# A change to a kernel

A Trainium2 kernel in raw Bass. Each change is traced through the code before it is run; then its result is given, and at the end why.

## The inputs

From the reference program:

~~~python
D_MODEL = 1024
BATCH = 1
SEQ = 256
DEPTH = 2
N_MIXERS = 2
CONV_WIDTH = 3
ATTN_GROUPS = ((128, 1), (512, 4), (2048, 16))
N_GROUPS = len(ATTN_GROUPS)
HEADS_PER_GROUP = 5
HEAD_DIM = 64
ATTN_WIDTH = N_GROUPS * HEADS_PER_GROUP * HEAD_DIM
ROPE_THETA = 10000.0
D_FF = 2816
N_EXPERTS = 8
TOP_K = 2
D_FF_EXPERT = 2816
RMS_EPS = 1e-6
N_EVEN = (DEPTH + 1) // 2
N_ODD = DEPTH // 2
GRID_W = 64
NA_HEADS = 4
SW_HEADS = 6
SW_KV_HEADS = 2
AX_HEADS = 6
AX_KV_HEADS = 2
MIX_WIDTH = (NA_HEADS + SW_HEADS + AX_HEADS) * HEAD_DIM
NA_WIN_ROWS = 8
NA_WIN_COLS = 16
SW_RADIUS = 128
BLOCK = 128
T5_BUCKETS = 32
T5_MAX_DIST = 128
FFN_HIDDEN = ((8 * D_MODEL + 3 * 256 - 1) // (3 * 256)) * 256
IN_SPLITS = (NA_HEADS * HEAD_DIM, NA_HEADS * HEAD_DIM, NA_HEADS * HEAD_DIM,
             SW_HEADS * HEAD_DIM, SW_KV_HEADS * HEAD_DIM, SW_KV_HEADS * HEAD_DIM,
             AX_HEADS * HEAD_DIM, AX_KV_HEADS * HEAD_DIM, AX_KV_HEADS * HEAD_DIM)
IN_WIDTH = sum(IN_SPLITS)
def setup_inputs(seed=0):
    out = dict(first_inputs(seed))
    for name, value in second_inputs(seed + 1).items():
        if name != "x":
            out[name + "_2"] = value
    return out
def setup_inputs(seed=0):
    import zlib
    import numpy as np
    out = dict(_drawn_inputs(seed))
    spreads = {}
    factors = {'g_attn_2': 8.0,
     'rpb_na_2': 5.952,
     'sink_sw_2': 8.0,
     't5_table_2': 7.857,
     'gq_ax_2': 8.0,
     'gk_ax_2': 8.0,
     'g_group_2': 8.0,
     'g_ffn_2': 8.0,
     'g_final_2': 5.45}
    for name, (base, spread) in spreads.items():
        noise = np.random.default_rng([zlib.crc32(name.encode()), seed]).standard_normal(out[name].shape)
        drawn = base * np.exp(spread * noise) if base else spread * noise
        out[name] = __import__('jax').numpy.asarray(drawn.astype(out[name].dtype))
    for name, factor in factors.items():
        out[name] = (out[name] * factor).astype(out[name].dtype)
    return out
~~~

## The kernel

This version passes the check below. Parts that the changes do not touch are left out, as marked.

~~~python
import math
from contextlib import ExitStack
import concourse.bass as bass
import numpy as np
from concourse import mybir
F32 = mybir.dt.float32
F32R = mybir.dt.float32r
I32 = mybir.dt.int32
U32 = mybir.dt.uint32
ALU = mybir.AluOpType
ACT = mybir.ActivationFunctionType
AXX = mybir.AxisListType.X
P = 128
S = 256
T = S // P
D = 1024
DC = D // P
F = 2816
FW = 256
STEPS = F // FW
FK = FW // P
E = 8
# ... lines 23 to 34 left out
REL = 2 * S - 1
UNIT = 1024
R = 11
H = 3
AHEAD = H
KR = 96
# ... lines 41 to 69 stand in the diff
        order += [(m, False, k, third) for k in range(DC) for third in range(2)]
        order += [(m, True, k, 2) for k in range(DC)]
    return order
MOD_ORDER = mod_order()
MOD_IN_CONV = MOD_GATE + MOD_COLS
MOD_OVER_FFN = 4 + (STEPS - 1) * STEP_UNITS - 2 * FK
# ... lines 76 to 112 left out
def build(nc, g, out, ctx):
    def sb(name, shape, dt=F32):
        return ctx.enter_context(nc.sbuf_tensor(name, shape, dt))
    def sem(name):
        return ctx.enter_context(nc.semaphore(name))
    x = sb("x_tokens", [P, T, D])
    xn = sb("x_normed", [P, T, D])
    hTh = sb("hT_high", [P, 10, S], F32R)
    hTl = sb("hT_low", [P, 10, S], F32R)
    table = sb("table", [P, C_W])
    cols = sb("cols", [P, V_ROWS])
# ... lines 124 to 131 stand in the diff
    mod_in = sb("mod_in", [P, MOD_SLOTS, MOD_W])
    raw = sb("raw_units", [P, R, UNIT])
    whi = sb("units_high", [P, H, UNIT], F32R)
    wlo = sb("units_low", [P, H, UNIT], F32R)
    small = sb("small", [P, 128])
    xstat = sb("head_stats", [P, 3, T, H2])
# ... lines 138 to 161 left out
    macc = ex("moe_sum", [P, T, D])
    yh = ex("y_high", [P, D], F32R)
    yl = ex("y_low", [P, D], F32R)
    hot = ex("gather_hot", [P, T, P])
    hotT = ex("scatter_hot", [P, S], F32R)
# ... lines 167 to 169 left out
    now = ex("rank_gate_now", [P, 2, T])
# ... lines 171 to 176 left out
    ps = ctx.enter_context(nc.psum_tensor("ps", [P, 8, 512], F32))
# ... lines 178 to 181 left out
    class Flow:
        def __init__(self, k):
            self.raw_in = [sem(f"raw_in{k}_{i}") for i in range(R)]
            self.hi = sem(f"unit_high{k}")
            self.lo = sem(f"unit_split{k}")
            self.used = sem(f"unit_used{k}")
            self.silu = sem(f"silu_done{k}")
            self.act = sem(f"act_done{k}")
            self.tr = sem(f"actT_in_psum{k}")
            self.ath = sem(f"actT_high{k}")
            self.atl = sem(f"actT_split{k}")
    fa, fb = Flow("A"), Flow("B")
# ... lines 194 to 201 left out
    s_min = [sem(f"mod_in{i}") for i in range(MOD_SLOTS)]
# ... lines 203 to 206 left out
    s_xn, s_htp, s_hth, s_htl = sem("xn_ready"), sem("hT_in_psum"), sem("hT_high_done"), sem("hT_split")
# ... lines 208 to 221 left out
    s_hb, s_hbe = sem("h_back_in_psum"), sem("h_tokens_ready")
    s_lg, s_le, s_lex, s_msk, s_rk, s_flag = (sem(n) for n in (
        "logits_in_psum", "top2_gap", "top2_exp", "route_masks", "ranks_in_psum", "passes_ready"))
# ... lines 225 to 231 stand in the diff
        v = kp(w)
        return lambda n: (v[:, 2 * (n % 4):2 * (n % 4) + 2, (n // 4) * width:(n // 4 + 1) * width], 2, width)
    def rows_source(w, rows=P):
        v = w.rearrange("(k p) n -> p k n", p=rows)
        return lambda n: (v[:, n, :], 1, D)
    def issue_unit(eng, f, n0, k, it, src, rows=P):
        n = n0 + k
        base = n - R + 1
        if not (isinstance(it, int) and base <= 0):
            eng.wait_ge(f.lo, base + FFN_UNITS * it)
        slot = raw[:rows, n % R, :]
        for dst, s in src(slot):
            eng.dma_start(dst, s).then_inc(f.raw_in[n % R], 16)
    def simple(sv, a, width):
        def put(slot):
            return [(slot[:, 0:a * width].rearrange("p (a n) -> p a n", a=a), sv)]
        return put
    def slot_table(kinds):
        seen, outv = [0] * R, []
        for n, loads in enumerate(kinds):
            seen[n % R] += 16 * loads
# ... lines 253 to 276 stand in the diff
        eng.activation(whi[:rows, n % H, 0:width], raw[:rows, n % R, 0:width], ACT.Copy).then_inc(f.hi, 1)
    def split_low(eng, f, n, it=0, rows=P, width=UNIT):
        eng.wait_ge(f.hi, n + 1 + FFN_UNITS * it)
        eng.tensor_tensor(wlo[:rows, n % H, 0:width], raw[:rows, n % R, 0:width],
                          whi[:rows, n % H, 0:width].bitcast(F32), ALU.subtract).then_inc(f.lo, 1)
    def product(pe, dst, ah, al, bh, bl, start, stop, **kw):
# ... lines 283 to 292 stand in the diff
                    return [(v[:, :, 0, :], gv[:, 2 * u:2 * u + 2, j * FW:(j + 1) * FW]),
# ... lines 294 to 301 stand in the diff
        if m < 4:
            w, b = g["mod_w"][m // 2, m % 2], g["mod_b"][m // 2, m % 2:m % 2 + 1]
        else:
            l, s = (m - 4) // 2, (m - 4) % 2
            w = g["w_mod_2"][l][:, s * 3 * D:(s + 1) * 3 * D]
            b = g["b_mod_2"][l:l + 1, s * 3 * D:(s + 1) * 3 * D]
# ... lines 308 to 313 left out
    def _(sp):
        sp.dma_start(table[:, :], g["c_table"]).then_inc(s_table, 16)
        mod_at, gain_gone = [0], []
        def mods(n):
            for q in range(mod_at[0], mod_at[0] + n):
                m, _, k, third = MOD_ORDER[q]
                w = mod_source(m)[0]
                if q >= MOD_SLOTS:
                    sp.wait_ge(s_mused, q - MOD_SLOTS + 1)
                if q >= MOD_BEFORE_SECOND and q % MOD_SLOTS == 0 and not gain_gone:
                    sp.wait_ge(s_fgu, 1)
                    gain_gone.append(q)
                sp.dma_start(mod_in[:, q % MOD_SLOTS, :], w[k * P:(k + 1) * P, third * MOD_W:(third + 1) * MOD_W])\
                    .then_inc(s_min[q % MOD_SLOTS], 16)
            mod_at[0] += n
        def phase(f, n0, count, src, it=0, rows=P, between=0):
            for k in range(count):
                issue_unit(sp, f, n0, k, it, src(k), rows)
                mods(spread(between, min(count, MOD_OVER_FFN), k))
# ... lines 333 to 335 left out
        def rows_of(w, rows=P):
# ... lines 337 to 339 left out
        sp.dma_start(x[:, :, :], g["x"].rearrange("b (t p) d -> p (b t) d", p=P)).then_inc(s_x, 16)
        phase(fa, N_CONV_IN, 24, blocks(g["conv_w_in"][0], 512), between=MOD_IN_CONV)
        phase(fa, N_CONV_OUT, 8, rows_of(g["conv_w_out"][0]))
        phase(fa, N_FFN0, FFN_UNITS, ffn_source(g["ffn_w_gate"][0], g["ffn_w_up"][0], g["ffn_w_down"][0]),
              between=MOD_GATE + MOD_COLS)
        phase(fa, N_QKV1, 24, blocks(g["attn_w_qkv"][0], 480), between=MOD_GATE + MOD_COLS)
        phase(fa, N_WO1, W1 // KR, rows_of(g["attn_w_o"][0], KR), rows=KR)
        mods(MOD_GATE + MOD_COLS)
# ... lines 348 to 365 stand in the diff
        for l in range(2):
            n0 = l * LAYER_UNITS
            phase(fb, n0 + N_IN2, 16, lambda k: blocks(g["w_in_2"][l], 512)(4 * ORDER_IN2[k // 4] + k % 4),
                  between=MOD_GATE)
            phase(fb, n0 + N_WO2, 8, rows_of(g["w_o_2"][l]))
            mods(MOD_COLS)
            phase(fb, n0 + N_FFN2, FFN_UNITS,
                  ffn_source(g["w_gu_2"][l][:, 0:F], g["w_gu_2"][l][:, F:2 * F], g["w_down_2"][l]),
                  between=MOD_GATE + (MOD_COLS if l == 0 else 0))
        sp.wait_ge(s_mused, len(MOD_ORDER))
        sp.dma_start(mod_in[:, 0, :], g["g_final_2"].partition_broadcast(P)).then_inc(s_fg, 16)
        sp.wait_ge(s_res, 9)
        sp.dma_start(out.rearrange("b (t p) d -> p (b t) d", p=P), x[:, :, :]).then_inc(s_store, 16)
        sp.wait_ge(s_store, 16)
    @block.gpsimd
    def _(pool):
        pool.memset(vecs, 0.0).then_inc(s_vz, 1)
        pool.wait_ge(s_vz, 1)
        rows = [(V_NORM, 32, g["norm_g"].rearrange("a b (k p) -> (a b k) p", p=P)),
# ... lines 385 to 392 left out
        for m in range(8):
# ... lines 394 to 396 left out
            pool.memset(mod_acc[:, 0:2 * D], 0.0).then_inc(s_az, 1)
            pool.wait_ge(s_az, m + 1)
            pool.dma_start(mod_acc[0:1, 0:2 * D], bias[:, 0:2 * D]).then_inc(s_bias, 16)
            if m:
                pool.wait_ge(s_gred, m)
            pool.memset(mod_acc[:, 2 * D:3 * D], 0.0).then_inc(s_gz, 1)
            pool.wait_ge(s_gz, m + 1)
            pool.dma_start(mod_acc[0:1, 2 * D:3 * D], bias[:, 2 * D:3 * D]).then_inc(s_gbias, 16)
# ... lines 405 to 410 left out
    HT = lambda s: 8 * s
# ... lines 412 to 432 left out
    def _(pe):
# ... lines 434 to 442 left out
        def sum_cols(m):
            pe.wait_ge(s_mused, mods_done(m, False))
            if m == 0:
                pe.wait_ge(s_cols, 1)
            for c in range(2 * DC):
                last = pe.matmul(ps[:, 7, c:c + 1], mod_acc[:, c * P:(c + 1) * P], ones[:, 0:1], start=True, stop=True)
            last.then_inc(s_mred, 1)
# ... lines 450 to 466 left out
        def conv_in():
            for n in range(24):
# ... lines 469 to 476 left out
                for ci in range(4):
                    bank = 2 * (nb % 2) + ci // 2
# ... lines 479 to 499 left out
        def project_in(f, n0, nblocks, width, s, q0):
            for b in range(nblocks):
# ... lines 502 to 504 left out
                for kpair in range(4):
# ... lines 506 to 517 left out
                    last.then_inc(f.used, 1)
# ... lines 519 to 547 left out
        def attention(a):
# ... lines 549 to 552 left out
            width = QKV2 if second else QKV1
            for i in range(n + 2):
                if i < n:
                    qc, qh, kc, kh, _ = heads[i]
# ... lines 557 to 587 left out
        def y_transposes(a):
# ... lines 589 to 591 left out
            for pair in range(chunks // 2):
                if pair >= 4:
                    pe.wait_ge(s_yTl, 2 * YT0[a] + 2)
                for i in range(2):
                    c = 2 * pair + i
                    for t in range(T):
# ... lines 598 to 618 stand in the diff
                                last = product(pe, ps[:, 4 + t, :],
                                               hTh[:, k, t * P:(t + 1) * P], hTl[:, k, t * P:(t + 1) * P],
                                               whi[:, n % H, kk * 512:(kk + 1) * 512],
# ... lines 622 to 657 stand in the diff
        conv_in()
        pe.wait_ge(s_htl, HT(1))
        sum_gate(0)
# ... lines 661 to 668 stand in the diff
        pe.wait_ge(s_htl, HT(3))
        sum_gate(2)
        sum_cols(3)
# ... lines 672 to 676 left out
        pe.wait_ge(s_htl, HT(4))
# ... lines 678 to 696 left out
        pe.matmul(ps[:, 6, 2 * E:3 * E], ones, m0, start=True, stop=False)
        pe.matmul(ps[:, 6, 2 * E:3 * E], ones, m1, start=False, stop=True).then_inc(s_rk, 1)
        def gather(value):
            pe.wait_ge(s_hot, value)
            for c in range(DC):
                for t in range(T):
# ... lines 703 to 751 stand in the diff
            sum_gate(s)
            pe.wait_ge(s_mga, s + 1)
            qk_transposes(1 + l)
            attention(1 + l)
            y_transposes(1 + l)
# ... lines 757 to 764 stand in the diff
        def link(ins):
            chain[0] += 1
# ... lines 767 to 782 left out
        def mod_gate(m):
# ... lines 784 to 786 left out
            ac.activation(gate_bc[:, :], ps[:, 4:6, :].rearrange("p a b -> p (a b)"), ACT.Copy).then_inc(s_mga, 1)
        def hT_high(s):
            ac.wait_ge(s_mcol, s + 1)
            for c in range(DC):
                ac.wait_ge(s_htp, 4 * s + c // 2 + 1)
                ac.activation(hTh[:, c, :], ps[:, 4 + c // 2, (c % 2) * S:(c % 2 + 1) * S], ACT.Identity,
                              scale=mod_ab[:, s % 2, 0, c:c + 1], bias=mod_ab[:, s % 2, 1, c:c + 1])\
                    .then_inc(s_hth, 1)
# ... lines 795 to 818 stand in the diff
            n, i0 = len(head_list(second)), HEADS_BEFORE[a]
            for i in range(n + 1):
                if i >= 1:
# ... lines 822 to 826 left out
                    ac.activation(probT[:, j % 2, :, :].rearrange("p a b -> p (a b)")[:, 0:w],
                                  ps[:, 6 + j % 2, 0:w], ACT.Copy).then_inc(s_pte, 1)
# ... lines 829 to 842 left out
        def bias_load(a, i):
            l = a - 1
            slot = i % 2
# ... lines 846 to 849 left out
            if i < 4:
                for t in range(T):
                    for r2 in range(2):
# ... lines 853 to 855 left out
                        ac.dma_start(dst, src).then_inc(s_bin[slot], 16)
            else:
                for t in range(T):
                    src = bass.AP(tensor=scratch.tensor, offset=(i - 4) * REL + P * t, ap=[[1, P], [1, S]])
                    ac.dma_start(masks[:, 1 + slot, t, :], src).then_inc(s_bin[slot], 16)
        YP0 = YT0
        def yT_high(a):
            w = KR if a == 0 else P
            chunks = W1 // KR if a == 0 else DC
            for c in range(chunks):
                ac.wait_ge(s_yTp, YP0[a] + c // 2 + 1)
                src = ps[0:w, 4 + (c // 2) % 4, (c % 2) * S:(c % 2 + 1) * S]
                if a == 0:
                    ac.activation(hTh[0:w, c, :], src, ACT.Copy).then_inc(s_yTh, 1)
                else:
                    gcol = V_GG + 8 * (a - 1) + c
                    ac.activation(hTh[0:w, c, :], src, ACT.Copy, scale=cols[:, gcol:gcol + 1]).then_inc(s_yTh, 1)
        ac.dma_start(rwf[:, :, :], g["router_w"][0].rearrange("(k p) e -> p k e", p=P)).then_inc(s_rw, 16)
        ac.wait_ge(s_rw, 16)
        ac.activation(rwh[:, :, :], rwf[:, :, :], ACT.Copy).then_inc(s_rwh, 1)
# ... lines 876 to 882 left out
        for nb in range(6):
# ... lines 884 to 886 left out
            if nb < 4:
                ac.wait_ge(fa.used, N_CONV_IN + 4 * nb + 4)
                for i in range(2):
                    dst = (bT, cT)[nb // 2][:, (nb % 2) * 1024 + i * 512:(nb % 2) * 1024 + (i + 1) * 512]
                    ac.activation(dst, ps[:, 2 * (nb % 2) + i, :], ACT.Copy).then_inc(s_cva, 1)
# ... lines 892 to 894 left out
        ac.wait_ge(fa.used, N_CONV_OUT)
        ac.activation(hTh[:, 0:DC, :].rearrange("p a b -> p (a b)"), cT, ACT.Copy).then_inc(s_cy, 1)
# ... lines 897 to 899 left out
        swiglu(fa, N_FFN0, 0, T, skip=AHEAD, hooks={STEPS: lambda: mod_gate(1)})
# ... lines 901 to 904 left out
        for b in range(6):
# ... lines 906 to 908 left out
            ac.wait_ge(fa.used, N_QKV1 + 4 * b + 4)
            ac.activation(qkv[:, b * 480:(b + 1) * 480], ps[:, 2 * (b % 2), 0:480], ACT.Copy).then_inc(s_qa, 1)
        mod_gate(2)
        for pair in range(8):
# ... lines 913 to 917 left out
            else:
                ac.activation(qkT[:, 2 * pair, :], src[:, 0:S], ACT.Copy)
                ac.activation(qkT[0:HD, 2 * pair + 1, :], src[0:HD, S:2 * S], ACT.Copy).then_inc(s_qte, 1)
# ... lines 921 to 934 left out
        def xe_high(v):
            ac.wait_ge(s_gat, v)
            ac.activation(hTh[:, 0:DC, 0:P], ps[:, 2:4, :].rearrange("p a (c s) -> p (a c) s", c=4), ACT.Copy)\
# ... lines 938 to 963 stand in the diff
            highs(fb, n0 + N_IN2, 0, AHEAD)
            hT_high(s)
# ... lines 966 to 969 left out
            for b in range(4):
# ... lines 971 to 973 left out
                ac.wait_ge(fb.used, n0 + N_IN2 + 4 * b + 4)
                c = ORDER_IN2[b]
                ac.activation(qkv[:, c * 512:(c + 1) * 512], ps[:, 2 * (b % 2), :], ACT.Copy).then_inc(s_qa, 1)
            mod_gate(s)
            for pair in range(7):
                ac.wait_ge(s_qtp, TRANS_BEFORE[1 + l] + pair + 1)
                ac.activation(qkT[:, 2 * pair:2 * pair + 2, :].rearrange("p a b -> p (a b)"),
                              ps[:, 4 + pair % 4, :], ACT.Copy).then_inc(s_qte, 1)
# ... lines 982 to 991 left out
    def _(ve):
# ... lines 993 to 1021 left out
        link(ve.scalar_tensor_tensor(out=sin_a, in0=rope_k[:, :, :], scalar=-c1, in1=cos_a, op0=ALU.mult, op1=ALU.add))
        link(ve.scalar_tensor_tensor(out=sin_a, in0=rope_k[:, :, :], scalar=-c2, in1=sin_a, op0=ALU.mult, op1=ALU.add))
        link(ve.scalar_tensor_tensor(out=sin_a, in0=rope_k[:, :, :], scalar=-c3, in1=sin_a, op0=ALU.mult, op1=ALU.add))
# ... lines 1025 to 1030 left out
        def mods(n):
            for q in range(mod_at[0], mod_at[0] + n):
                m, gate, k, third = MOD_ORDER[q]
# ... lines 1034 to 1037 left out
                ve.wait_ge(s_min[q % MOD_SLOTS], 16 * (q // MOD_SLOTS + 1))
                if k >= 1:
                    ve.wait_ge(s_mused, q if gate else q - 1)
# ... lines 1041 to 1083 left out
        def hT_low(s, whole=None):
            for pair in range(DC // 2):
# ... lines 1086 to 1093 left out
                for c in (2 * pair, 2 * pair + 1):
                    src = whole[:, c, :] if whole is not None else act[:, c % 2, :]
                    last = ve.tensor_tensor(hTl[:, c, :], src, hTh[:, c, :].bitcast(F32), ALU.subtract)
                    last.then_inc(s_htl, 1)
                ve.wait_ge(s_htl, 8 * s + 2 * pair + 2)
# ... lines 1099 to 1124 stand in the diff
            letters = "abc"[:len(shape) - 1]
            kw = {k: v for k, v in zip(letters, shape[1:])}
            tmp = [xn[:, :, :].rearrange("p a b -> p (a b)")[:, i * 512:i * 512 + n]
# ... lines 1128 to 1132 left out
            ve.tensor_tensor(view_a, tmp[0], tmp[1], ALU.subtract).then_inc(dch, 1)
# ... lines 1134 to 1143 left out
        def attention(a, extra=lambda i: None):
# ... lines 1145 to 1147 left out
            for i in range(n + 1):
                if i < n:
                    slot = i % 2
                    if second and i < 10:
                        BIN[slot][0] += 64 if i < 4 else 32
                        ve.wait_ge(s_bin[slot], BIN[slot][0])
# ... lines 1154 to 1182 left out
        def yT_low(a):
            w = KR if a == 0 else P
            chunks = W1 // KR if a == 0 else DC
            for pair in range(chunks // 2):
                ve.wait_ge(s_yTh, 2 * YT0[a] + 2 * pair + 2)
                for c in (2 * pair, 2 * pair + 1):
                    src = ps[0:w, 4 + pair % 4, (c % 2) * S:(c % 2 + 1) * S]
                    hi = hTh[0:w, c, :].bitcast(F32)
                    if a == 0:
                        ve.tensor_tensor(hTl[0:w, c, :], src, hi, ALU.subtract).then_inc(s_yTl, 1)
                    else:
                        gcol = V_GG + 8 * (a - 1) + c
                        ve.scalar_tensor_tensor(out=hTl[0:w, c, :], in0=src, scalar=cols[:, gcol:gcol + 1], in1=hi,
                                                op0=ALU.mult, op1=ALU.subtract).then_inc(s_yTl, 1)
# ... lines 1197 to 1199 left out
        ve.tensor_tensor(rwl[:, :, :], rwf[:, :, :], rwh[:, :, :].bitcast(F32), ALU.subtract).then_inc(s_rws, 1)
# ... lines 1201 to 1245 left out
        ve.tensor_tensor(hTl[:, 0:DC, :], cT, hTh[:, 0:DC, :].bitcast(F32), ALU.subtract).then_inc(s_cyT, 1)
        lows(fa, N_CONV_OUT, AHEAD, 8)
        ve.wait_ge(fa.used, N_FFN0)
# ... lines 1249 to 1253 left out
        swiglu(fa, N_FFN0, 0, T, skip=AHEAD, between=MOD_GATE + MOD_COLS)
        ve.wait_ge(fa.used, N_QKV1)
# ... lines 1256 to 1263 left out
        for b in range(6):
# ... lines 1265 to 1268 left out
            ve.wait_ge(fa.used, N_QKV1 + 4 * b + 4)
# ... lines 1270 to 1285 left out
        sm = xstat[:, 1, :, 0:H1].rearrange("p t (g h) -> p t g h", g=3)
# ... lines 1287 to 1314 left out
        yT_low(0)
        lows(fa, N_WO1, AHEAD, W1 // KR, KR)
        ve.wait_ge(fa.used, N_MOE)
# ... lines 1318 to 1327 stand in the diff
        i8 = table[:, C_I8:C_I8 + E]
        for t in range(T):
            link(ve.max(rt[:, 2, t, :], rt[:, 1, t, :]))
# ... lines 1331 to 1347 left out
        link(ve.scalar_tensor_tensor(out=rank[:, :, 0:E], in0=ps[:, 6, 0:T * E].rearrange("p (t e) -> p t e", t=T),
                                     scalar=1000.0, in1=rt[:, 0, :, :], op0=ALU.add, op1=ALU.mult))
# ... lines 1350 to 1352 left out
        link(ve.reduce_max(small[0:1, 10:11], ps[0:1, 6, 2 * E:3 * E], AXX))
        ve.tensor_scalar(flag[0:1, 0:1], small[0:1, 10:11], P + 0.5, None, ALU.is_gt).then_inc(s_flag, 1)
        for t in range(T):
            last = ve.tensor_scalar(hot[:, t, :], table[:, C_IO:C_IO + P], rank[:, t, 0:1], None, ALU.is_equal)
        last.then_inc(s_hot, 1)
        def xe_low(v):
# ... lines 1359 to 1374 stand in the diff
                ve.wait_ge(s_now, it + 1)
                for t in range(T):
# ... lines 1377 to 1401 stand in the diff
        for l in range(2):
            n0 = l * LAYER_UNITS
# ... lines 1404 to 1406 left out
            lows(fb, n0 + N_IN2, 0, AHEAD)
# ... lines 1408 to 1437 left out
            for b in range(4):
# ... lines 1439 to 1442 left out
                ve.wait_ge(fb.used, n0 + N_IN2 + 4 * b + 4)
# ... lines 1444 to 1513 left out
~~~

## The check

Each version is built for the chip and then run in the instruction-level simulator with its race detector on. The run must end, and the outputs must be finite and agree with the reference within bounds. A version can fail by a data race, a semaphore race, a deadlock, NaN or inf, wrong values, a read of memory that it has not written, or a refusal by the build. The simulator fills memory that was never written with NaN and refuses most reads of bytes that still belong to an earlier tile. The race detector takes semaphore waits and drains, with what follows from them, as order. Queue order serves between TensorE's matmuls and transposes, except in the row-tile case below; on another engine it does not order a compute instruction's write after an earlier compute instruction's read, whatever the distance. It also counts as data races, when nothing orders them, two engines on one PSUM bank and 32-partition quadrant, reads included; two matmuls from different row tiles of one tiling mode into one bank and quadrant; and two Pool instructions in which different Q7 cores both read or both write the same 16 partitions, the cores being counted from each operand's start partition. A wait on an engine's compute instruction covers its earlier compute instructions. Most reads of SBUF or PSUM bytes last written under another tensor's name are refused, padding included.

## Change 1, to the kernel above

~~~diff
--- before.py
+++ after.py
@@ -41,29 +41,46 @@
 STEP_UNITS = 4 + FK
 FFN_UNITS = STEPS * STEP_UNITS
 MOD_W = 1024
-MOD_SLOTS = 4
+MOD_SLOTS = 3
 MOD_COLS, MOD_GATE = 2 * DC, DC
 N_CONV_IN, N_CONV_OUT = 0, 24
 N_FFN0 = 32
 N_QKV1 = N_FFN0 + FFN_UNITS
 N_WO1 = N_QKV1 + 24
 N_MOE = N_WO1 + W1 // KR
-assert N_MOE % R == 0 and N_MOE % H == 0 and FFN_UNITS % R == 0 and FFN_UNITS % H == 0
+N_NEXT = N_MOE - 2 * FK
+assert FFN_UNITS % R == 0 and FFN_UNITS % H == 0
 N_IN2, N_WO2, N_FFN2 = 0, 16, 24
 LAYER_UNITS = N_FFN2 + FFN_UNITS
 V_NORM, V_C, V_CONV, V_GA, V_GF, V_GG, V_ROWS = 0, 32, 48, 72, 88, 104, 120
 C_ID, C_ONE, C_LT, C_IO, C_I8, C_FREQ, C_COS, C_SIN = 0, 128, 256, 384, 512, 520, 552, 616
 C_W = 680
-def ffn_order():
-    order = []
-    for j in range(STEPS + 2):
-        if j < STEPS:
-            order += [("gu", j, u) for u in range(4)]
-        if j >= 2:
-            order += [("down", j - 2, u) for u in range(FK)]
-    return order
-ORDER = ffn_order()
-POS = {key: k for k, key in enumerate(ORDER)}
+class Plan:
+    def __init__(self, steps, gate_up, since):
+        self.steps, self.gate_up, self.since, self.order = steps, gate_up, since, []
+        for j in steps:
+            if self.gu(j):
+                self.order += [("gu", j, u) for u in range(4)]
+            if self.down(j):
+                self.order += [("down", j - 2, u) for u in range(FK)]
+        self.pos = {key: k for k, key in enumerate(self.order)}
+    def gu(self, j):
+        return self.gate_up and j < STEPS
+    def turn(self, j):
+        return self.since <= j - 1 < STEPS
+    def down(self, j):
+        return self.since <= j - 2
+    def units(self, j):
+        return [k for k, (kind, i, _) in enumerate(self.order) if i == (j if kind == "gu" else j - 2)]
+    def loads(self):
+        return [2 if key[0] == "gu" else 1 for key in self.order]
+WHOLE = Plan(range(STEPS + 2), True, 0)
+FIRST = Plan(range(STEPS), True, 0)
+NEXT = Plan(range(STEPS), True, -2)
+LAST = Plan(range(2), False, -2)
+def act_slot(i):
+    i %= STEPS
+    return 2 if i == STEPS - 1 else i % 2
 def mod_order():
     order = []
     for m in range(8):
@@ -124,8 +141,8 @@
     silu_c = sb("silu_c", [P, 16])
     gu_silu = sb("gu_silu", [P, T, FW])
     act = sb("act", [P, T, FW])
-    aTh = sb("aT_high", [P, 2, FK, S], F32R)
-    aTl = sb("aT_low", [P, 2, FK, S], F32R)
+    aTh = sb("aT_high", [P, 3, FK, S], F32R)
+    aTl = sb("aT_low", [P, 3, FK, S], F32R)
     gate_bc = sb("gate_bc", [P, D])
     mod_ab = sb("mod_ab", [P, 2, 2, DC])
     mod_acc = sb("mod_acc", [P, 3 * D])
@@ -225,7 +242,6 @@
     s_hot, s_gat, s_xeh, s_xel = sem("gather_hot_ready"), sem("gathered"), sem("xe_high"), sem("xe_split")
     s_hTp, s_hTe = sem("hotT_in_psum"), sem("hotT_out")
     s_yh, s_yl, s_scat, s_macc = sem("y_high_done"), sem("y_split"), sem("scattered"), sem("moe_added")
-    s_mz = sem("moe_zeroed")
     s_store = sem("stored")
     kp = lambda w: w.rearrange("(k p) n -> p k n", p=P)
     def blocks_source(w, width):
@@ -253,24 +269,21 @@
             outv.append(seen[n % R])
         return outv, seen
     loads_a = [1] * N_MOE
-    for k, key in enumerate(ORDER):
-        if key[0] == "gu":
-            loads_a[N_FFN0 + k] = 2
-    in_a, seen_a = slot_table(loads_a)
-    moe_loads, moe_seen = slot_table([2 if key[0] == "gu" else 1 for key in ORDER])
+    loads_a[N_FFN0:N_FFN0 + FFN_UNITS] = WHOLE.loads()
+    in_a, seen_a = slot_table(loads_a + FIRST.loads() + NEXT.loads())
+    _, next_seen = slot_table([0] * (N_NEXT % R) + NEXT.loads())
     loads_b = []
     for _ in range(2):
-        loads_b += [1] * N_FFN2 + [2 if key[0] == "gu" else 1 for key in ORDER]
+        loads_b += [1] * N_FFN2 + WHOLE.loads()
     in_b, _ = slot_table(loads_b)
-    def arrived(f, n, it):
+    def arrived(f, n, it, fewer=0):
         if f is fb:
             return f.raw_in[n % R], in_b[n]
-        if n < N_MOE:
+        if isinstance(it, int) and it == 0:
             return f.raw_in[n % R], in_a[n]
-        k = n - N_MOE
-        return f.raw_in[k % R], seen_a[k % R] + moe_loads[k] + it * moe_seen[k % R]
-    def split_high(eng, f, n, it=0, rows=P, width=UNIT):
-        sm, v = arrived(f, n, it)
+        return f.raw_in[n % R], in_a[n + FFN_UNITS] - fewer - next_seen[n % R] + next_seen[n % R] * it
+    def split_high(eng, f, n, it=0, rows=P, width=UNIT, fewer=0):
+        sm, v = arrived(f, n, it, fewer)
         eng.wait_ge(sm, v)
         if not isinstance(it, int) or n >= H:
             eng.wait_ge(f.used, n - H + 1 + FFN_UNITS * it)
@@ -283,10 +296,10 @@
         pe.matmul(dst, ah, bh, start=start, stop=False, **kw)
         pe.matmul(dst, ah, bl, start=False, stop=False, **kw)
         return pe.matmul(dst, al, bh, start=False, stop=stop, **kw)
-    def ffn_source(wg, wu, wd):
+    def ffn_source(wg, wu, wd, before=None, plan=WHOLE):
         gv, uv = kp(wg), kp(wu)
         def src(k):
-            kind, j, u = ORDER[k]
+            kind, j, u = plan.order[k]
             if kind == "gu":
                 def put(slot):
                     v = slot.rearrange("p (a b n) -> p a b n", a=2, b=2)
@@ -294,8 +307,8 @@
                             (v[:, :, 1, :], uv[:, 2 * u:2 * u + 2, j * FW:(j + 1) * FW])]
             else:
                 def put(slot):
-                    r0 = (j * FK + u) * P
-                    return [(slot[:, :], wd[r0:r0 + P, :])]
+                    r0 = (j % STEPS * FK + u) * P
+                    return [(slot[:, :], (before if j < 0 else wd)[r0:r0 + P, :])]
             return put
         return src
     def mod_source(m):
@@ -348,18 +361,22 @@
         wg = g["moe_w_gate"].rearrange("o e d f -> (o e d) f")
         wu = g["moe_w_up"].rearrange("o e d f -> (o e d) f")
         wd = g["moe_w_down"].rearrange("o e f d -> (o e f) d")
-        def experts_pass(it, e):
-            phase(fa, N_MOE, FFN_UNITS,
-                  ffn_source(wg[bass.ds(e * D, D), :], wu[bass.ds(e * D, D), :], wd[bass.ds(e * F, F), :]), it)
-        with sp.Fori(0, E) as it:
-            experts_pass(it, it)
+        def expert_units(plan, n0, it, e, prev):
+            phase(fa, n0, len(plan.order),
+                  ffn_source(wg[bass.ds(e * D, D), :], wu[bass.ds(e * D, D), :], wd[bass.ds(e * F, F), :],
+                             wd[bass.ds(prev * F, F), :], plan), it)
+        expert_units(FIRST, N_MOE, 0, 0, 0)
+        with sp.Fori(1, E) as it:
+            expert_units(NEXT, N_NEXT, it, it, it - 1)
         sp.wait_ge(s_flag, 1)
         more = sp.value_load(flag[0:1, 0:1], min_val=0, max_val=1)
         with sp.If(more > 0):
-            with sp.Fori(E, 2 * E) as it:
-                experts_pass(it, it - E)
+            expert_units(NEXT, N_NEXT, E, 0, E - 1)
+            with sp.Fori(E + 1, 2 * E) as it:
+                expert_units(NEXT, N_NEXT, it, it - E, it - E - 1)
         with sp.Else():
             sp.nop()
+        expert_units(LAST, N_NEXT, E + E * more, 0, E - 1)
         sp.wait_ge(s_mused, MOD_BEFORE_SECOND)
         sp.wait_ge(fa.lo, N_MOE + E * FFN_UNITS + E * FFN_UNITS * more)
         sp.dma_start(mod_in[:, 0, :], g["final_g"].partition_broadcast(P)).then_inc(s_fg, 16)
@@ -598,21 +615,20 @@
                         at = i * S + t * P
                         last = pe.transpose(ps[0:w, 4 + pair % 4, at:at + P], xn[:, t, c * w:(c + 1) * w], ident)
                 last.then_inc(s_yTp, 1)
-        def swiglu(f, n0, step0, tiles, it=0, first=(), hooks=None, gate=None):
+        def swiglu(f, n0, step0, tiles, plan=WHOLE, it=0, first=(), hooks={}, gate=None, ht=None):
             units, steps = FFN_UNITS * it, STEPS * it
-            for j in range(STEPS + 2):
-                if j < STEPS:
+            for j in plan.steps:
+                if plan.gu(j):
                     if j == 0:
                         for sm, v in first:
                             pe.wait_ge(sm, v)
                     else:
                         pe.wait_ge(f.act, step0 + j + steps)
                     for u in range(4):
-                        n = n0 + POS["gu", j, u]
+                        n = n0 + plan.pos["gu", j, u]
                         pe.wait_ge(f.lo, n + 1 + units)
-                        if j == 0 and first:
-                            if hooks is None:
-                                pe.wait_ge(s_htl, max(4, 2 * u + 2) + first_ht)
+                        if j == 0 and ht is not None:
+                            pe.wait_ge(s_htl, max(4, 2 * u + 2) + ht)
                         for t in range(tiles):
                             for kk in range(2):
                                 k = 2 * u + kk
@@ -622,36 +638,35 @@
                                                wlo[:, n % H, kk * 512:(kk + 1) * 512],
                                                start=k == 0, stop=k == DC - 1)
                         last.then_inc(f.used, 1)
-                if hooks is not None and ("before_T", j) in hooks:
-                    hooks["before_T", j]()
-                if 1 <= j <= STEPS:
+                if plan.turn(j):
                     i = j - 1
                     pe.wait_ge(f.act, step0 + i + 1 + steps)
-                    if not (isinstance(it, int) and step0 + i == 0):
+                    if not (isinstance(it, int) and step0 + i + steps == 0):
                         pe.wait_ge(f.atl, step0 + i + steps)
                     for t in range(tiles):
                         for kk in range(FK):
                             at = kk * S + t * P
                             last = pe.transpose(ps[:, 6, at:at + P], act[:, t, kk * P:(kk + 1) * P], ident)
                     last.then_inc(f.tr, 1)
-                if hooks is not None and ("after_T", j) in hooks:
-                    hooks["after_T", j]()
+                if j in hooks:
+                    hooks[j]()
                 if j == STEPS and gate is not None:
                     sum_gate(gate)
-                if j >= 2:
+                if plan.down(j):
                     i = j - 2
                     pe.wait_ge(f.atl, step0 + i + 1 + steps)
                     for kk in range(FK):
-                        n = n0 + POS["down", i, kk]
+                        n = n0 + plan.pos["down", i, kk]
                         pe.wait_ge(f.lo, n + 1 + units)
                         for t in range(tiles):
                             for half in range(2):
                                 last = product(pe, ps[:, 2 * t + half, :],
-                                               aTh[:, i % 2, kk, t * P:(t + 1) * P],
-                                               aTl[:, i % 2, kk, t * P:(t + 1) * P],
+                                               aTh[:, act_slot(i), kk, t * P:(t + 1) * P],
+                                               aTl[:, act_slot(i), kk, t * P:(t + 1) * P],
                                                whi[:, n % H, half * 512:(half + 1) * 512],
                                                wlo[:, n % H, half * 512:(half + 1) * 512],
-                                               start=i == 0 and kk == 0, stop=i == STEPS - 1 and kk == FK - 1)
+                                               start=i == 0 and kk == 0,
+                                               stop=i % STEPS == STEPS - 1 and kk == FK - 1)
                         last.then_inc(f.used, 1)
         sum_cols(0)
         normed_T(0)
@@ -661,8 +676,7 @@
         project_out(fa, N_CONV_OUT, DC, P, lambda k: (s_cyT, 1))
         sum_cols(1)
         normed_T(1)
-        first_ht = HT(1)
-        swiglu(fa, N_FFN0, 0, T, first=[(s_htl, HT(1) + 4)], gate=1)
+        swiglu(fa, N_FFN0, 0, T, ht=HT(1), gate=1)
         sum_cols(2)
         normed_T(2)
         project_in(fa, N_QKV1, 6, 480, 2, 0)
@@ -703,49 +717,58 @@
                     last = pe.matmul(ps[:, 2 + c // 4, (c % 4) * P:(c % 4 + 1) * P], xn[:, t, c * P:(c + 1) * P],
                                      hot[:, t, :], start=t == 0, stop=t == T - 1)
             last.then_inc(s_gat, 1)
-        def scatter(t, yl_value, macc_value):
-            if t == 0:
-                pe.wait_ge(s_yl, yl_value)
-                pe.wait_ge(s_hTe, yl_value)
-            pe.wait_ge(s_macc, macc_value)
+        def scatter(t, bank):
             for half in range(2):
-                pe.matmul(ps[:, 2 + half, :], hotT[:, t * P:(t + 1) * P], yh[:, half * 512:(half + 1) * 512],
+                pe.matmul(ps[:, bank + half, :], hotT[:, t * P:(t + 1) * P], yh[:, half * 512:(half + 1) * 512],
                           start=True, stop=False)
-                last = pe.matmul(ps[:, 2 + half, :], hotT[:, t * P:(t + 1) * P],
+                last = pe.matmul(ps[:, bank + half, :], hotT[:, t * P:(t + 1) * P],
                                  yl[:, half * 512:(half + 1) * 512], start=False, stop=True)
             last.then_inc(s_scat, 1)
         pe.wait_ge(s_hbe, 2)
         gather(1)
         pe.wait_ge(s_mga, 4)
-        def expert(it):
-            def scat0():
-                scatter(0, it + 1, 1 + 2 * it)
-            def scat1():
-                scatter(1, it + 1, 2 + 2 * it)
+        def expert(it, plan, n0):
+            before = plan is NEXT
+            def outputs_split():
+                pe.wait_ge(s_yl, it)
+                pe.wait_ge(s_hTe, it)
+            def scatter_0():
+                scatter(0, 2)
+            def scatter_1():
+                pe.wait_ge(s_macc, 2 * it)
+                scatter(1, 2)
             def hot_T():
                 for t in range(T):
                     last = pe.transpose(ps[:, 7, t * P:(t + 1) * P], hot[:, t, :], ident)
                 last.then_inc(s_hTp, 1)
-            swiglu(fa, N_MOE, STEPS, 1, it, first=[(s_xel, it + 1), (fa.act, STEPS + STEPS * it)],
-                   hooks={("after_T", 1): scat0, ("after_T", 2): scat1, ("after_T", 3): hot_T,
-                          ("before_T", STEPS): lambda: gather(it + 2)})
-        with pe.Fori(0, E) as it:
-            expert(it)
+            hooks = {2: outputs_split, 3: scatter_0, 4: scatter_1} if before else {}
+            hooks[5] = hot_T
+            hooks[STEPS - 2] = lambda: gather(it + 2)
+            swiglu(fa, n0, STEPS, 1, plan, it, first=[(s_xel, it + 1), (fa.act, STEPS + STEPS * it)], hooks=hooks)
+        expert(0, FIRST, N_MOE)
+        with pe.Fori(1, E) as it:
+            expert(it, NEXT, N_NEXT)
         pe.wait_ge(s_flag, 1)
         more = pe.value_load(flag[0:1, 0:1], min_val=0, max_val=1)
         with pe.If(more > 0):
             with pe.Fori(E, 2 * E) as it:
-                expert(it)
+                expert(it, NEXT, N_NEXT)
         with pe.Else():
             pe.nop()
         done = E + E * more
+        swiglu(fa, N_NEXT, STEPS, 1, LAST, done)
+        sum_cols(4)
         pe.wait_ge(s_xel, done + 1)
-        scatter(0, done + 1, 1 + 2 * done)
-        scatter(1, done + 1, 2 + 2 * done)
+        pe.wait_ge(fa.act, STEPS + STEPS * done)
+        pe.wait_ge(s_yl, done)
+        pe.wait_ge(s_hTe, done)
+        scatter(0, 2)
+        scatter(1, 4)
         for l in range(2):
             n0 = l * LAYER_UNITS
             s = 4 + 2 * l
-            sum_cols(s)
+            if l:
+                sum_cols(s)
             normed_T(s)
             project_in(fb, n0 + N_IN2, 4, 512, s, 6 + 4 * l)
             pe.wait_ge(s_htl, HT(s + 1))
@@ -757,8 +780,7 @@
             project_out(fb, n0 + N_WO2, DC, P, lambda k: (s_yTl, 2 * YT0[1 + l] + k + 1))
             sum_cols(s + 1)
             normed_T(s + 1)
-            first_ht = HT(s + 1)
-            swiglu(fb, n0 + N_FFN2, l * STEPS, T, first=[(s_htl, HT(s + 1) + 4)], gate=s + 1)
+            swiglu(fb, n0 + N_FFN2, l * STEPS, T, ht=HT(s + 1), gate=s + 1)
     @block.scalar
     def _(ac):
         chain = [0]
@@ -795,24 +817,25 @@
         def highs(f, n0, a, b, rows=P, width=UNIT):
             for k in range(a, b):
                 split_high(ac, f, n0 + k, 0, rows, width)
-        def swiglu(f, n0, step0, tiles, it=0, skip=0, hooks=None):
-            for j in range(STEPS + 2):
-                ks = [POS[key] for key in ORDER if (key[0] == "gu" and key[1] == j) or (key[0] == "down" and key[1] == j - 2)]
-                for k in ks:
+        def swiglu(f, n0, step0, tiles, plan=WHOLE, it=0, skip=0, hooks={}):
+            for j in plan.steps:
+                for i, k in enumerate(plan.units(j)):
                     if k >= skip:
-                        split_high(ac, f, n0 + k, it)
-                if j < STEPS:
-                    ac.wait_ge(f.used, n0 + POS["gu", j, 3] + 1 + FFN_UNITS * it)
-                    if not (isinstance(it, int) and step0 + j == 0):
+                        split_high(ac, f, n0 + k, it, fewer=16 if plan is LAST else 0)
+                    if (j, i) in hooks:
+                        hooks[j, i]()
+                if plan.gu(j):
+                    ac.wait_ge(f.used, n0 + plan.pos["gu", j, 3] + 1 + FFN_UNITS * it)
+                    if not (isinstance(it, int) and step0 + j + STEPS * it == 0):
                         ac.wait_ge(f.act, step0 + j + STEPS * it)
                     ac.activation(gu_silu[:, 0:tiles, :], ps[:, 4:4 + tiles, 0:FW], ACT.Silu).then_inc(f.silu, 1)
-                if 1 <= j <= STEPS:
+                if plan.turn(j):
                     i = j - 1
                     ac.wait_ge(f.tr, step0 + i + 1 + STEPS * it)
-                    ac.activation(aTh[:, i % 2, :, 0:tiles * P],
+                    ac.activation(aTh[:, act_slot(i), :, 0:tiles * P],
                                   ps[:, 6, :].rearrange("p (k s) -> p k s", k=FK)[:, :, 0:tiles * P], ACT.Copy)\
                         .then_inc(f.ath, 1)
-                if hooks is not None and j in hooks:
+                if j in hooks:
                     hooks[j]()
         def attention(a):
             second = a > 0
@@ -938,26 +961,36 @@
                 .then_inc(s_xeh, 1)
         ac.wait_ge(s_lg, 1)
         xe_high(1)
-        ac.wait_ge(s_mz, 1)
-        def expert(it):
+        def y_high(it):
+            ac.wait_ge(fa.used, N_NEXT + NEXT.pos["down", -1, FK - 1] + 1 + FFN_UNITS * it)
+            ac.activation(yh[:, :], ps[:, 0:2, :].rearrange("p a b -> p (a b)"), ACT.Copy).then_inc(s_yh, 1)
+        def expert(it, plan, n0):
             def hotT_out():
                 ac.wait_ge(s_hTp, it + 1)
+                if plan is NEXT:
+                    ac.wait_ge(s_scat, 2 * it)
                 ac.activation(hotT[:, :], ps[:, 7, 0:S], ACT.Copy).then_inc(s_hTe, 1)
             def gathered():
+                ac.wait_ge(fa.used, n0 + plan.pos["gu", STEPS - 1, 3] + 1 + FFN_UNITS * it)
                 xe_high(it + 2)
-            swiglu(fa, N_MOE, STEPS, 1, it, hooks={3: hotT_out, STEPS: gathered})
-            ac.wait_ge(fa.used, N_MOE + FFN_UNITS + FFN_UNITS * it)
-            ac.wait_ge(s_scat, 2 + 2 * it)
-            ac.activation(yh[:, :], ps[:, 0:2, :].rearrange("p a b -> p (a b)"), ACT.Copy).then_inc(s_yh, 1)
-        with ac.Fori(0, E) as it:
-            expert(it)
+            hooks = {(2, 1): lambda: y_high(it)} if plan is NEXT else {}
+            hooks[5] = hotT_out
+            hooks[STEPS - 1, 4 + FK - 1] = gathered
+            swiglu(fa, n0, STEPS, 1, plan, it, hooks=hooks)
+        expert(0, FIRST, N_MOE)
+        with ac.Fori(1, E) as it:
+            expert(it, NEXT, N_NEXT)
         ac.wait_ge(s_flag, 1)
         more = ac.value_load(flag[0:1, 0:1], min_val=0, max_val=1)
         with ac.If(more > 0):
             with ac.Fori(E, 2 * E) as it:
-                expert(it)
+                expert(it, NEXT, N_NEXT)
         with ac.Else():
             ac.nop()
+        done = E + E * more
+        swiglu(fa, N_NEXT, STEPS, 1, LAST, done)
+        ac.wait_ge(fa.used, N_MOE + FFN_UNITS * done)
+        ac.activation(yh[:, :], ps[:, 0:2, :].rearrange("p a b -> p (a b)"), ACT.Copy).then_inc(s_yh, 1)
         for l in range(2):
             n0 = l * LAYER_UNITS
             s = 4 + 2 * l
@@ -1099,26 +1132,27 @@
         def lows(f, n0, a, b, rows=P, width=UNIT):
             for k in range(a, b):
                 split_low(ve, f, n0 + k, 0, rows, width)
-        def swiglu(f, n0, step0, tiles, it=0, skip=0, hooks=None, between=0):
-            for j in range(STEPS + 2):
-                ks = [POS[key] for key in ORDER if (key[0] == "gu" and key[1] == j) or (key[0] == "down" and key[1] == j - 2)]
-                for k in ks:
+        def swiglu(f, n0, step0, tiles, plan=WHOLE, it=0, skip=0, hooks={}, between=0):
+            for j in plan.steps:
+                for i, k in enumerate(plan.units(j)):
                     if k >= skip:
                         split_low(ve, f, n0 + k, it)
                     mods(spread(between, MOD_OVER_FFN, k))
-                if j < STEPS:
+                    if (j, i) in hooks:
+                        hooks[j, i]()
+                if plan.gu(j):
                     ve.wait_ge(f.silu, step0 + j + 1 + STEPS * it)
-                    if not (isinstance(it, int) and step0 + j == 0):
+                    if not (isinstance(it, int) and step0 + j + STEPS * it == 0):
                         ve.wait_ge(f.tr, step0 + j + STEPS * it)
                     ve.tensor_tensor(act[:, 0:tiles, :], gu_silu[:, 0:tiles, :], ps[:, 4:4 + tiles, FW:2 * FW],
                                      ALU.mult).then_inc(f.act, 1)
-                if 1 <= j <= STEPS:
+                if plan.turn(j):
                     i = j - 1
                     ve.wait_ge(f.ath, step0 + i + 1 + STEPS * it)
-                    ve.tensor_tensor(aTl[:, i % 2, :, 0:tiles * P],
+                    ve.tensor_tensor(aTl[:, act_slot(i), :, 0:tiles * P],
                                      ps[:, 6, :].rearrange("p (k s) -> p k s", k=FK)[:, :, 0:tiles * P],
-                                     aTh[:, i % 2, :, 0:tiles * P].bitcast(F32), ALU.subtract).then_inc(f.atl, 1)
-                if hooks is not None and j in hooks:
+                                     aTh[:, act_slot(i), :, 0:tiles * P].bitcast(F32), ALU.subtract).then_inc(f.atl, 1)
+                if j in hooks:
                     hooks[j]()
         def rotate(view_a, view_b, cs, sn, shape):
             n = int(np.prod(shape[1:]))
@@ -1318,10 +1352,6 @@
         residual(2, from_banks)
         norm(3)
         ve.memset(macc[:, :, :], 0.0).then_inc(s_macc, 1)
-        ve.memset(yh[:, :].bitcast(F32), 0.0)
-        ve.memset(yl[:, :].bitcast(F32), 0.0).then_inc(s_yl, 1)
-        ve.memset(hotT[:, :].bitcast(F32), 0.0).then_inc(s_hTe, 1)
-        ve.memset(now[:, :, :], 0.0).then_inc(s_mz, 1)
         hT_low(3, hf)
         ve.wait_ge(s_lg, 1)
         link(ve.tensor_copy(rt[:, 1, :, :], ps[:, 7, 0:T * E].rearrange("p (t e) -> p t e", t=T)))
@@ -1359,16 +1389,20 @@
             ve.wait_ge(s_xeh, v)
             ve.tensor_tensor(hTl[:, 0:DC, 0:P], ps[:, 2:4, :].rearrange("p a (c s) -> p (a c) s", c=4),
                              hTh[:, 0:DC, 0:P].bitcast(F32), ALU.subtract).then_inc(s_xel, 1)
-        def add_scattered(t, value):
+        def add_scattered(t, bank, value):
             ve.wait_ge(s_scat, value)
-            ve.scalar_tensor_tensor(out=macc[:, t, :], in0=ps[:, 2:4, :].rearrange("p a b -> p (a b)"),
+            ve.scalar_tensor_tensor(out=macc[:, t, :], in0=ps[:, bank:bank + 2, :].rearrange("p a b -> p (a b)"),
                                     scalar=now[:, 1, t:t + 1], in1=macc[:, t, :], op0=ALU.mult, op1=ALU.add)\
                 .then_inc(s_macc, 1)
+        def y_low(value):
+            ve.wait_ge(s_yh, value)
+            ve.tensor_tensor(yl[:, :], ps[:, 0:2, :].rearrange("p a b -> p (a b)"), yh[:, :].bitcast(F32),
+                             ALU.subtract).then_inc(s_yl, 1)
         xe_low(1)
-        def expert(it):
+        def expert(it, plan, n0):
             def next_hot():
                 ve.wait_ge(s_hTp, it + 1)
-                ve.wait_ge(s_macc, 3 + 2 * it)
+                ve.wait_ge(s_macc, 1 + 2 * it)
                 ve.tensor_copy(now[:, 1, :], gts[:, :, bass.ds(it, 1)].rearrange("p t o -> p (t o)"))
                 ve.tensor_copy(now[:, 0, :], rank[:, :, bass.ds(it + 1, 1)].rearrange("p t o -> p (t o)"))\
                     .then_inc(s_now, 1)
@@ -1377,25 +1411,30 @@
                     last = ve.tensor_scalar(hot[:, t, :], table[:, C_IO:C_IO + P], now[:, 0, t:t + 1], None,
                                             ALU.is_equal)
                 last.then_inc(s_hot, 1)
-            swiglu(fa, N_MOE, STEPS, 1, it,
-                   hooks={1: lambda: add_scattered(0, 1 + 2 * it), 2: lambda: add_scattered(1, 2 + 2 * it),
-                          3: next_hot, STEPS: lambda: xe_low(it + 2)})
-            ve.wait_ge(s_yh, it + 1)
-            ve.tensor_tensor(yl[:, :], ps[:, 0:2, :].rearrange("p a b -> p (a b)"), yh[:, :].bitcast(F32),
-                             ALU.subtract).then_inc(s_yl, 1)
-        with ve.Fori(0, E) as it:
-            expert(it)
+            hooks = {}
+            if plan is NEXT:
+                hooks[2, 1] = lambda: y_low(it)
+                hooks[3] = lambda: add_scattered(0, 2, 2 * it - 1)
+                hooks[4] = lambda: add_scattered(1, 2, 2 * it)
+            hooks[5] = next_hot
+            hooks[STEPS - 1, 4 + FK - 1] = lambda: xe_low(it + 2)
+            swiglu(fa, n0, STEPS, 1, plan, it, hooks=hooks)
+        expert(0, FIRST, N_MOE)
+        with ve.Fori(1, E) as it:
+            expert(it, NEXT, N_NEXT)
         ve.wait_ge(s_flag, 1)
         more = ve.value_load(flag[0:1, 0:1], min_val=0, max_val=1)
         with ve.If(more > 0):
             with ve.Fori(E, 2 * E) as it:
-                expert(it)
+                expert(it, NEXT, N_NEXT)
         with ve.Else():
             ve.nop()
         done = E + E * more
-        add_scattered(0, 1 + 2 * done)
-        add_scattered(1, 2 + 2 * done)
-        ve.wait_ge(s_macc, 3 + 2 * done)
+        swiglu(fa, N_NEXT, STEPS, 1, LAST, done)
+        y_low(done)
+        add_scattered(0, 2, 2 * done - 1)
+        add_scattered(1, 4, 2 * done)
+        ve.wait_ge(s_macc, 1 + 2 * done)
         residual(3, lambda t: macc[:, t, :])
         final_norm(1).then_inc(s_fgu, 1)
         ve.wait_ge(s_fgu, 1)
~~~

### Trace

1. Diff in order.
 - `MOD_SLOTS` goes 4 to 3: `mod_in`, `s_min`.
 - `N_NEXT = N_MOE - 2 * FK` is new. Class `Plan` replaces `ORDER`/`POS`, with plans WHOLE, FIRST, NEXT and LAST. `act_slot` is new.
 - `aTh`/`aTl` get three slots. `s_mz` is removed.
 - `in_a`, `next_seen` and `arrived(..., fewer)` give new counts for `raw_in`.
 - `ffn_source` takes `before` and `plan`.
 - SP issues FIRST, seven NEXT, optionally eight more, then LAST.
 - PE: `swiglu` goes by plan; the scatter, `hot_T` and gather hooks move (banks 0-7); a LAST call comes before `sum_cols(4)`.
 - ACT: `swiglu` goes by plan; `y_high` moves inside the next expert; a LAST call comes after.
 - VE: `swiglu` goes by plan; memsets of `yh`, `yl`, `hotT` and `now` are dropped; `y_low`, `add_scattered` and `next_hot` move; a LAST call comes after.

2. Constants. STEPS = 2816/256 = 11, FK = 2, STEP_UNITS = 6, FFN_UNITS = 66. W1//KR is 960/96 = 10 (taking W1 as the reference's ATTN_WIDTH; its line is left out), so N_FFN0 = 32, N_QKV1 = 98, N_WO1 = 122, N_MOE = 132, N_NEXT = 128. 66 is divisible by 11 and by 3, so the assert holds. Space: each of `aTh` and `aTl` grows by 2·256·4 = 2048 bytes per partition, and `mod_in` shrinks by 1024·4 = 4096. Net zero.

3. Plan lengths.
 - WHOLE: 44 gate/up units plus down for j = 2..12, 22 units: 66, in the old order.
 - FIRST: 44 + 2·9 = 62 units, n = 132..193.
 - NEXT: `down(j)` is `-2 <= j - 2`, true from j = 0, so 66 units. At it = 1 they run from 128 + 66 = 194 to 259, following FIRST without a gap.
 - LAST: `range(2)`, no gate/up, down -2 and -1: 4 units, n = 128..131 plus 66·done.

4. Do the raw arrival counts fit? `in_a` covers 132 + 62 + 66 = 260 entries. For it >= 1 the value is `in_a[n + FFN_UNITS] - fewer - next_seen[n % R] + next_seen[n % R] * it`; at it = 1 it is the plain table entry, and later trips add one full NEXT pass per slot. `[0] * (N_NEXT % R)` shifts by 7, matching 128 % 11. In LAST the units sit where gu0 units (two loads) were counted, but have one load each; `fewer=16` removes exactly that, and the four units use four distinct slots. The counts agree.

5. Is an activation slot overwritten while PE still reads it? `act_slot` gives i = 10 or -1 slot 2, i = 9 or -2 slot 1, i = 0 slot 0. At NEXT j = 1, slot 0 is rewritten for i = 0; its former reader is down 8 at j = 10 of the previous plan, issued before the transposes whose `f.tr` ACT awaits. Slot 1 at j = 2 follows down -2 at j = 0. Slot 2 at `j = 0` was last read by the earlier down -1 from it = 2 on, and at it = 1 by FFN0's down 10. `ac.wait_ge(f.tr, step0 + i + 1 + STEPS * it)` orders each ACT write; VE's `aTl` write follows through `f.ath`.

6. Do the dropped memsets leave unwritten reads? In FIRST there is no scatter and no `add_scattered`, so `yh`, `yl` and `hotT` are not read. `now[:, 1, :]` is written in `next_hot` (hook 5 of it = 0) before `add_scattered` at hook 3 of it = 1. `hotT` is written by `hotT_out` in FIRST, and PE's `outputs_split` waits `s_hTe >= 1`. These reads are covered.

7. Scatter chain at it = 1. ACT's `y_high` waits used 128 + 11 + 1 + 66 = 206, the last down -1 unit; VE's `y_low` gives `s_yl` = 1; PE at j = 2 waits `s_yl >= 1` before down 0 restarts banks 0-1. `scatter_0` at j = 3 writes banks 2-3, and VE waits `s_scat >= 1`, giving `s_macc` = 2. `scatter_1` waits `s_macc >= 2`. `next_hot` waits `s_macc >= 3`, reached after both adds. At it = 7 the same formulas give 14 and 15, consistent. The gather at j = 9 waits on `s_hot`, which VE raises after its adds, so banks 2-3 are free.

8. Can an engine cycle arise in NEXT j = 0? PE runs gu0, then the transposes for i = -1 need `f.act >= 11 + 11·it`, which the previous expert supplied. VE's `act` at j = 0 needs `f.tr >= 11 + 11·it`, given by those transposes. VE has already done the lows for units 4 and 5 before that. No cycle here, and the trips it = 1..7 run through.

9. LAST on PE: which transposes does it perform? The intent would be only i = -1, since no gate/up runs. The test is `return self.since <= j - 1 < STEPS` with since = -2.
 - j = 0: i = -1, -2 <= -1 < 11, true. Wait `f.act >= 11 - 1 + 1 + 88 = 99` for done = 8.
 - j = 1: i = 0, -2 <= 0 < 11, also true. Nothing in `turn` consults `gate_up`. The wait is `pe.wait_ge(f.act, step0 + i + 1 + steps)` = 11 + 0 + 1 + 88 = 100.

10. Can `fa.act` reach 100? Its only increment is VE's multiply under `if plan.gu(j)`. FFN0 gives 11, FIRST gives 11, seven NEXT trips give 77: total 99. LAST has `gate_up` False, so `gu(0)` and `gu(1)` are False and VE adds nothing. Layers after it use `fb`. If more = 1, done = 16: supply 11 + 176 = 187, wait 188. It falls one short either way.

11. Does anything release it? ACT at LAST j = 1 takes the same `plan.turn(j)` and waits `f.tr >= 100`, which PE would raise only after its own stuck wait. VE waits `f.ath >= 100`, raised only by ACT. PE is therefore stopped before down -1 of the last expert, and `y_high`'s final wait `N_MOE + FFN_UNITS * done` = 660 is never met either. SP is eventually held on `s_fgu`, `s_mused` or `s_res`. The three engines wait for ever.

12. Remaining places. `MOD_SLOTS` = 3 is used symbolically in the printed waits `16 * (q // MOD_SLOTS + 1)` and `q - MOD_SLOTS + 1`; lines 1034 to 1037 are left out. The final `scatter(1, 4)` goes to banks 4-5, but is never reached. New operands are the same kinds, in the same memories, as before.

13. Weighing: no race or uninitialised read shows in the printed lines before LAST, while the stall at LAST j = 1 is certain on every schedule and independent of the data. The forecast is that the run will not end: PE waits for a 100th `fa.act` increment that no instruction issues.

Verdict before the run: it deadlocks (chance of passing: 3 in 100).

### Result

The version deadlocked.

~~~text
DeadlockException: Deadlock detected!
simulate(): machine quiescent with 9 timeline(s) still parked — deadlock:
  The program has branches, so an instruction said to be still to come may never run.
  Core 0: PE is stuck at I-7493 (EventSemaphore, just before kernel.py:649): act_doneA (Sem115) is 99 and must be >= 100. DVE I-15672 (TensorTensor, kernel.py:1147) would have added 1, but DVE has gone past it and it hasn't run.
  Core 0: SP is stuck at I-2156 (DMACopy, kernel.py:339): final_gain_used (Sem210) is 0 and must be >= 1. DVE I-16107 (TensorTensor, kernel.py:1115) would add 1, but comes 31 instructions after I-16054, where DVE is stuck.
  Core 0: PL is stuck at I-2800 (Memset, kernel.py:414): mod_cols_in_psum (Sem171) is 4 and must be >= 5. PE I-7531 (Matmult, kernel.py:465) would add 1, but comes 32 instructions after I-7493, where PE is stuck; 3 more instructions would add to it.
  Core 0: ACT is stuck at I-12726 (Activation, kernel.py:835): actT_in_psumA (Sem116) is 99 and must be >= 100. PE I-7495 (Matmult, kernel.py:649) would add 1, but comes 2 instructions after I-7493, where PE is stuck.
  Core 0: DVE is stuck at I-16054 (TensorTensor, kernel.py:1152): actT_highA (Sem117) is 99 and must be >= 100. ACT I-12726 (Activation, kernel.py:835) would add 1, but 
~~~

## Trying a fix

Steps 9 to 11 found it: PE at 649, `act_doneA` 99 of 100; ACT short on `actT_in_psumA`, DVE on `actT_highA`, both 99. `Plan.turn` must refuse i = 0 for `LAST`; mending it there serves all three engines at once.

~~~diff
--- before.py
+++ after.py
@@ -68,5 +68,5 @@
         return self.gate_up and j < STEPS
     def turn(self, j):
-        return self.since <= j - 1 < STEPS
+        return self.since <= j - 1 < (STEPS if self.gate_up else 0)
     def down(self, j):
         return self.since <= j - 2
~~~

`LAST` now turns only i = -1 at j = 0, whose waits for 99 are met; the other plans keep their turns. Its four units carry `fa.used` and `fa.lo` to 660, and `s_yh`, `s_yl` and `s_hTe` reach 8. The risk lies behind the old stall: the final scatter into banks 4-5, the early `sum_cols(4)`, and three `mod_in` slots in left-out lines. The printed waits appear to cover these, so a pass is likely. Chance of passing: 85 in 100.

The patched version passed the check.

The run confirms that `LAST` drains with its single turn and that the final scatter, the early `sum_cols(4)` and the three `mod_in` slots pass in the simulator; the patched version was not run on a chip. The failing run's counts belong to done = 8, so the `more` = 1 path is not confirmed. The patch cures the fault, adds no wait and gives up nothing. The three `if plan.turn(j):` tests could be narrowed instead.

## Why change 1 failed

The deciding rule is that a wait for a count ends only if enough increments are issued to reach that count. Before the change, every transpose turn i from 0 to 10 followed a gate/up step that raised `f.act` in the same loop. `LAST` has no gate/up steps, so its only legitimate turn is the one left over from the plan before.

A chip would hang too: the code issues no further increment, and the Trainium skill's page on debugging hangs lists unsatisfiable waits as a cause.

The trace in hindsight. Steps 9 and 10 decided it, and they hold. Step 11 left open which of three waits would hold SP; the message settles it as `s_fgu` (`final_gain_used`). Step 2 took W1 from the reference because its line is left out; the deadlock does not depend on it. Step 12 set aside the left-out lines 1034 to 1037, and the patched version bears out the three-slot staging in the simulator. The trace named no second fault, and the patched version showed none.

To carry over. When a pipelined loop is cut into plans and a drain plan drops the producer stage, evaluate each stage's predicate at every step of that plan, and count the producer's increments against the last wait.
